# A change to a kernel

A Trainium2 kernel in raw Bass. Each change is traced through the code before it is run; then its result is given, and at the end why.

## The inputs

From the reference program:

~~~python
D_MODEL = 1024
BATCH = 1
SEQ = 256
DEPTH = 1
D_MIX = D_MODEL
GDN_HEADS = 4
GDN_HEAD_DIM = 128
GDN_WIDTH = GDN_HEADS * GDN_HEAD_DIM
CONV_WIDTH = 5
CHUNK = 64
SWA_HEADS = 8
SWA_HEAD_DIM = 64
SWA_WIDTH = SWA_HEADS * SWA_HEAD_DIM
DILATION_PATTERNS = ((128, 1), (512, 4), (2048, 16))
BAND_BLOCK = 64
REL_BUCKETS = 32
REL_MAX_DISTANCE = 1024
D_FF = 2816
EPS = 1e-6
NEG_BIG = -1e30
SPLITS = (3 * GDN_WIDTH, GDN_WIDTH, 2 * GDN_HEADS, 2 * GDN_HEADS, 3 * SWA_WIDTH)
N_IN = sum(SPLITS)
DEPTH_2 = 2
CTX_LEN = 256
GRID_W = 64
HALF = 0.5
N_ADA = 9
CONV_CH = 384
CONV_K = 31
N_HEADS = 8
Q_LORA = 384
KV_LORA = 256
QK_NOPE = 64
QK_ROPE = 32
V_DIM = 64
ROPE_AXIS = QK_ROPE // 2
ROPE_BASE = 10000.0
ATTN_SCALE = (QK_NOPE + QK_ROPE) ** -0.5
Q_BLOCK = 128
FOURIER_GROUPS = 4
FOURIER_GROUP_CH = 128
FOURIER_WIDTH = FOURIER_GROUPS * FOURIER_GROUP_CH
MIX_WIDTH = 2 * CONV_CH + Q_LORA + KV_LORA + QK_ROPE + FOURIER_WIDTH
N_BRANCH = 3
_drawn_inputs = setup_inputs
def setup_inputs(seed=0):
    out = dict(first_inputs(seed))
    for name, value in second_inputs(seed + 1).items():
        if name != "x":
            out[name + "_2"] = value
    return out
def setup_inputs(seed=0):
    import zlib
    import numpy as np
    out = dict(_drawn_inputs(seed))
    spreads = {}
    factors = {'ffn1_norm': 5.448,
     'mix_norm': 4.137,
     'gdn_norm_w': 6.761,
     'q_norm_w': 8.0,
     'k_norm_w': 8.0,
     'rel_bias': 3.091,
     'ffn2_norm': 7.583,
     'final_norm': 2.769,
     'ctx_2': 4.593,
     'g_ffn1_2': 8.0,
     'g_mix_2': 8.0,
     'b_dw_2': 33.544,
     'ln_g_conv_2': 44.355,
     'ln_b_conv_2': 47.88,
     'b_pw_conv_2': 31.231,
     'g_qnorm_2': 8.0,
     'w_uq_2': 2.726,
     'g_kvnorm_2': 8.0,
     'b_fourier_2': 34.124,
     'b_bgate_2': 23.101,
     'g_ffn2_2': 8.0,
     'g_final_2': 7.767}
    for name, (base, spread) in spreads.items():
        noise = np.random.default_rng([zlib.crc32(name.encode()), seed]).standard_normal(out[name].shape)
        drawn = base * np.exp(spread * noise) if base else spread * noise
        out[name] = jnp.asarray(drawn.astype(out[name].dtype))
    for name, factor in factors.items():
        out[name] = (out[name] * factor).astype(out[name].dtype)
    return out
~~~

## The kernel

This version passes the check below. Parts that the changes do not touch are left out, as marked.

~~~python
import math
from contextlib import ExitStack
from dataclasses import dataclass
import numpy as np
import concourse.bass as bass
from concourse import mybir
F32 = mybir.dt.float32
F32R = mybir.dt.float32r
ALU = mybir.AluOpType
ACT = mybir.ActivationFunctionType
AX = mybir.AxisListType.X
D, T, FF = 1024, 256, 2816
NF = FF // 128
EPS = 1e-6
UC = 1024
NR, NH, AHEAD = 4, 3, 2
# ... lines 17 to 25 left out
    at, out = 0, {}
# ... lines 27 to 77 left out
    def get(self):
        assert not all(self.held)
        while self.held[self.n % len(self.held)]:
            self.n += 1
        i = self.n % len(self.held)
        self.n += 1
        self.held[i] = True
        return Place(i, self.free[i])
# ... lines 86 to 90 left out
    def done(self, place, *events):
        self.free[place.i], self.held[place.i] = events, False
# ... lines 93 to 123 left out
        for _ in range(min(start, width - len(active))):
# ... lines 125 to 153 left out
def beside(main, *others):
    for _ in rounds((main, *others), 1 + len(others)):
        pass
class Plan:
    def __init__(self):
        self.steps, self.units, self.at = [], [], 0
        self.PS, self.TM, self.SM = Ring(8), Ring(7), Ring(8)
        self.SS, self.RB = Ring(1), Ring(2)
        self.view, self.lastU = "U0", None
# ... lines 163 to 167 left out
    def add(self, kind, **f):
        self.steps.append(Step(kind, **f))
    def weights(self, pieces):
        units, unit, n = [], [], 0
        for p in pieces:
            if n + p[3] > UC:
                units.append((n, unit))
                unit, n = [], 0
            unit.append((p, n))
            n += p[3]
        units.append((n, unit))
        out = []
        for n, unit in units:
            for i, (p, c) in enumerate(unit):
                out.append((len(self.units), c, p[3], i == len(unit) - 1))
            self.units.append((self.at, n, unit))
            self.at += 128 * n
        return tuple(out)
    def raw_only(self, u):
        return self.units[u][2][0][0][0][:3] == "adt"
    def with_splits(self):
        cut = [u for u in range(len(self.units)) if not self.raw_only(u)]
        place = {u: i for i, u in enumerate(cut)}
        steps, used, done, top, late = [], set(), 0, 0, []
        self.slot = {u: i % NH for u, i in place.items()}
        self.ring = {u: i % NR for u, i in place.items()}
        self.cut = cut
        self.rows = [u for u in range(len(self.units)) if self.raw_only(u)]
        self.over = {u: cut[i - NH] if i >= NH else None for u, i in place.items()}
        for s in self.steps:
            if s.kind == "fetch":
                turns = [s.u]
            elif s.kind == "ahead":
                turns = [top + 1]
            else:
                turns = sorted({wt[0] for wt in s.wts} & place.keys())
            for u in turns:
# ... lines 205 to 211 stand in the diff
            while late and (not late[0][0] or late[0][1] in turns and s.kind not in ("fetch", "ahead")):
                steps.append(Step("split_lo", u=late.pop(0)[1]))
            if s.kind not in ("fetch", "ahead"):
                steps.append(s)
                used |= {wt[0] for wt in s.wts if wt[3]}
# ... lines 217 to 219 left out
    def gemm(self, key, pieces, n, m=128, x=None, need=(), wts=None, b=None, **f):
        b = b or self.PS.get()
        self.add("gemm", key=key, wts=wts or self.weights(pieces), x=x or self.view, n=n, m=m, b=b, need=need, **f)
        if not x:
            self.lastU = ("mm", key)
        return b
    def fetch(self, pieces):
        wts = self.weights(pieces)
        self.add("fetch", u=wts[-1][0])
        return wts
    def pair(self, keys, wts, n, need):
        b, b2 = self.PS.get(), self.PS.get()
        self.add("pair", key=keys, wts=wts, x=self.view, n=n, b=b, b2=b2, need=need)
        self.lastU = ("mm", keys[1])
        self.add("ahead")
        return b, b2
    def begin(self, keys, pieces, order, need, first_st):
        wts, h = self.weights(pieces[0]), order[0]
        b, b2 = self.PS.get(), self.PS.get()
# ... lines 239 to 243 left out
        for _ in range(4):
            next(between, None)
        one = self.weights(pieces[1])
        b3 = self.gemm((keys[2], "first"), None, 256, wts=again(one), o=256 * h)
        for _ in between:
# ... lines 249 to 251 left out
        self.gemm(keys[2], None, 256, wts=one, b=b3, o=256 * h)
# ... lines 253 to 255 left out
        for m, wts in tiles:
# ... lines 257 to 260 left out
        for m, wts in tiles:
# ... lines 262 to 275 left out
        for _ in work:
# ... lines 277 to 282 left out
    def x_add(self, key, n, b, gate, o=0):
        self.add("x_add", key=key, n=n, o=o, b=b, arg=gate)
        self.PS.done(b, ("x_add", key))
    def ada(self, n, junk):
        for l, b in [next(self.adas) for _ in range(n)]:
            self.add("ada", key=(l, b), arg=(l, b) not in self.hold, wts=self.weights([(f"adt{l}", b, 0, 1024)]), need=junk[0].after + junk[1].after)
# ... lines 289 to 295 stand in the diff
            self.add("norm", key=(name, k), n=256, t=t, rb=rb, need=(wait_u,))
            if k:
                self.add("norm_lo", key=(name, k - 1), n=256, t=late)
                self.TM.done(late, ("ul", (name, k - 1)))
            late = t
            if k == 5:
# ... lines 302 to 308 stand in the diff
        for k in range(8):
            t = self.TM.get()
            self.add(kind, key=(name, k, h), n=256, o=256 * h, x=view, t=t, rb=rb, need=(wait_u,), arg=(l, i))
            if k:
                self.add("anorm_lo", key=(name, k - 1, h), n=256, o=256 * h, x=view, t=late, arg=(l, i))
                self.TM.done(late, ("ul", (name, k - 1, h)))
            late = t
            if k < 7:
                yield
        self.add("anorm_lo", key=(name, 7, h), n=256, o=256 * h, x=view, t=late, arg=(l, i))
        self.TM.done(late, ("ul", (name, 7, h)))
        yield
    def halves(self, name):
        return [tuple(("ul", (name, k, h)) for k in range(8)) for h in range(2)]
    def first_of(self, p):
        return [(p + x, k, 0, 128) for k in range(8) for x in "gu"]
# ... lines 325 to 341 stand in the diff
                self.ada(share(turns + 1) - share(turns), junk)
                turns += 1
        self.add("exp_table")
        stat = stat or Stat(self, p, n)
        for m in range(8 if n == 256 else 7):
            if m > 5 and beside:
                for _ in range(4):
                    next(beside)
# ... lines 350 to 355 stand in the diff
            self.TM.done(t, *([("ada_x", self.last_ada)] if self.last_ada else []))
# ... lines 357 to 383 stand in the diff
            yield from self.ada_half(*norm, 0, rb, "fnorm")
            for k in range(8):
                self.add("final1", key=k, rb=rb)
            self.RB.done(rb, ("final1", 7))
            self.RB.done(rc, ("nt", ("n10", 7, 1)))
        self.block2(self.begin_ffn("f10", (1, 0), self.halves("n10"), state))
    def block2(self, begun):
        olds = ("mm", ("f2", "d", 7))
        for l in range(2):
# ... lines 393 to 395 left out
            norm = (f"nm{l}", l, 1, self.lastU, "U0" if l else "U1")
# ... lines 397 to 400 left out
            norm = (f"n2{l}", l, 2, self.lastU, "U0" if l else "U1")
            self.view = norm[-1]
            if l:
# ... lines 404 to 408 left out
                keys = [(p, "g", 0), (p, "u", 0)]
                begun = dict(zip(keys, self.pair(keys, wts, n, self.halves(norm[0])[0])))
                olds = ("mm", (f"wout{l}", 7))
            else:
                wout = lambda m: [(f"wout{l}", k, 128 * m, 128) for k in range(8)]
                second = self.seam((f"wout{l}",), [(m, wout(m)) for m in (5, 6, 7)], f"Y{l}", (), (l, 1), stat, norm)
                begun = self.begin_ffn(p, (0, 1), self.halves(norm[0]), second)
                olds = ("mm", (f"wout{l}", 7, 1))
            stat = self.ffn(p, n, begun, (l, 2), (olds,))
            if not l:
                norm = ("n11", 1, 0, self.lastU, "U1")
                second = self.seam((p, "d"), [(7, self.down(p, 7))], p, (), (l, 2), stat, norm)
                begun = self.begin_ffn("f11", (0, 1), self.halves("n11"), second)
                olds = ("mm", (p, "d", 7, 1))
# ... lines 423 to 443 stand in the diff
        def conv_silu(g):
            while not set(range(4 * g, 4 * g + 4)) <= done:
                yield
            self.add("conv_silu", key=g)
            yield ("A", 1050),
            silued.add(g)
        def gate(h):
# ... lines 451 to 472 left out
        def decay():
            yield from PS.room(2)
            yield from TM.room()
            b, b2, t = PS.get(), PS.get(), TM.get()
# ... lines 477 to 503 left out
        def by_token(i, base, dst):
# ... lines 505 to 507 left out
            b = PS.get()
            self.add("tok_tr", key=(i, base), b=b)
            yield ("P", 1100),
            self.add("tok_out", key=(i, base), b=b, arg=dst, need=(old,))
            PS.done(b, ("tok_out", (i, base)))
            yield ("D", 680),
# ... lines 514 to 520 stand in the diff
            yield from PS.room()
            b2 = PS.get()
            self.add("qk_sum", key=j, t=t, t2=t2, b=b2)
            TM.done(t, ("qk_mm", j))
            PS.done(b2, ("qk_ln", j))
            yield ("P", 430), ("A", 410), ("A", 410)
# ... lines 527 to 531 left out
        def attn_v():
            yield from PS.room(2)
            b, b2 = PS.get(), PS.get()
# ... lines 535 to 576 left out
        def band_out(c):
            while not {2 * c, 2 * c + 1} <= oh:
                yield
            yield from PS.room()
            b = PS.get()
# ... lines 582 to 588 stand in the diff
        first_o, roots = {}, []
        self.add("gain_root")
        self.add("neg", x="UO")
        def delta(order, d):
            i = order if d == 0 else 1 - order
# ... lines 594 to 671 left out
        for _ in rounds([*[delta(o, d) for o in range(2) for d in range(2)], gates(), context()], 6):
# ... lines 673 to 681 left out
        wout = lambda ms, ks: [("wout", k, 128 * m, 128) for m in ms for k in ks]
        banks, need = {}, tuple(("ol", k // 2) if k < 4 else ("bl", k - 4) for k in range(8))
# ... lines 684 to 696 left out
        stat = Stat(self, "wout", 256)
        for m in range(8):
            if m % 2 == 0:
                wts = self.weights(wout((m, m + 1), range(4)))
            b = self.gemm(("wout", m), None, 256, x="UO", need=need, wts=wts[m % 2 * 4:m % 2 * 4 + 4], b=banks[m], start=False,
                          lag=7)
# ... lines 703 to 708 stand in the diff
        PS, TM, SM = self.PS, self.TM, self.SM
        win = lambda c: [(f"win{l}", k, c, 128) for k in range(8)]
        self.add("mix2_load", key=l, n=n, need=(old,))
        QR, KR, PT, AR = Ring(3), Ring(3), Ring(2), Ring(3)
        keys = [("cg", l, 0), ("ca", l, 0), ("cg", l, 1)]
        pieces = [[(f"win{l}", k, c, 128) for k in range(8) for c in (384, 0)], win(512)]
        ctx = iter(())
        if l:
            wts, b, b2 = self.weights(pieces[0]), PS.get(), PS.get()
# ... lines 718 to 721 left out
            first = dict(zip(keys, (b, b2)))
        else:
            first = self.begin(keys, pieces, (0, 1), need, second)
# ... lines 725 to 783 left out
        prepared, todo, krt, begun, gated = {}, {}, set(), [], {}
        def attention():
# ... lines 786 to 850 left out
            def soft(h, s):
# ... lines 852 to 854 left out
                k0, nk = (0, 512) if s == 0 else (256, 256)
# ... lines 856 to 942 left out
        def branch(i, x, wname, nk, done, alone, some=2):
# ... lines 944 to 979 left out
        stat = Stat(self, f"wout{l}", n)
# ... lines 981 to 986 left out
class Stat:
    def __init__(self, plan, name, n, kind="sq"):
        self.p, self.name, self.n, self.i, self.late, self.kind = plan, name, n, 0, None, kind
        self.w = 512 if kind == "sq2" else n
        self.ss, self.halves, self.ended = plan.SS.get(), {}, 0
    def add_(self, src, k, *need):
        p = self.p
        if self.i == 0:
            p.add(self.kind, key=(self.name, 0), n=self.n, x=src, arg=k, t=None, rb=self.ss, need=need)
        else:
            self.settle()
            t = p.TM.get()
            p.add(self.kind, key=(self.name, self.i), n=self.n, x=src, arg=k, t=t, need=need)
            self.late = t
        self.i += 1
# ... lines 1002 to 1008 left out
    def half(self, h, src, m, need):
        p = self.p
        self.settle()
        last, late = self.halves.get(h, (("sq_add", (self.name, self.i - 1)), None))
# ... lines 1013 to 1017 left out
        t, key = p.TM.get(), (self.name, m, h)
# ... lines 1019 to 1030 left out
    def rsqrt_half(self, h, count, rb=None):
        p, name = self.p, (self.name, h)
        last, (key, t) = self.halves[h]
        b = self.ones(name, last, ("sq", key), 256, 256 * h, t)
        rb = rb or p.RB.get()
# ... lines 1036 to 1042 left out
    def rsqrt(self, count, ring=None, o=0):
        p = self.p
        ring = ring or p.RB
        b, rb = self.whole(), ring.get()
        p.add("root", key=self.name, n=self.n, o=o, b=b, rb=rb, arg=(count, "TM" if ring is p.TM else "RB"))
        p.PS.done(b, ("st_ln", self.name))
        return Norm(rb.i, rb.after, self.name)
    def rsqrt_final(self):
        p = self.p
        b, rb = self.whole(), p.RB.get()
# ... lines 1053 to 1055 left out
def again(wts):
    return tuple((u, c, m, False) for u, c, m, _ in wts)
@dataclass(frozen=True)
class Norm(Place):
    name: object
DELTA = {"delta_mm": ("dl_e1", "dl_e2", "dl_e3", "dl_e4", "dl_kkm", "dl_kqm", "dl_tr", "dl_wt0", "dl_y1", "dl_pm", "dl_wm", "dl_wtm",
# ... lines 1062 to 1068 stand in the diff
    def __init__(self):
        self.count, self.value, self.sem = {}, {}, {}
    def up(self, event, *keys, by=1):
        name = SHARED.get(event, event)
        self.count[name] = self.count.get(name, 0) + by
        for k in keys:
            self.value[event, k] = self.count[name]
        return self.sem.get(name), by
    def landed(self, event, *keys):
        return self.up(event, *keys, by=16)
    def at(self, event, key):
        return SHARED.get(event, event), self.value[event, key] if self.sem else 1
# ... lines 1081 to 1087 left out
    def wait_ge(self, name, value):
        if self.seen.get(name, 0) < value:
            self.seen[name] = value
            if self.S.sem:
                self.eng.wait_ge(self.S.sem[name], value)
    def each(self, events):
        for name, key in events:
            self.wait_ge(*self.S.at(name, key))
# ... lines 1096 to 1104 left out
def program(plan, nc, stack, wstream, cols, consts, consts2, bias, xin, cvec, out):
    S = Signals()
    up, at, landed = S.up, S.at, S.landed
    def sb(name, shape, dt=F32, st=None):
        return (st or stack).enter_context(nc.sbuf_tensor(name, shape, dt))
    X = sb("X", [128, 8, 512])
    U = sb("U", [128, 2 * 4096 + 64], F32R)
# ... lines 1112 to 1122 left out
    w_raw = sb("w_raw", [128, NR, UC])
# ... lines 1124 to 1127 left out
    HI = {f"U{i}": U[:, 48 - 48 * i:4144 - 48 * i].rearrange("p (k t) -> p k t", k=8) for i in range(2)}
    LO = {f"U{i}": U[:, 4144 - 48 * i:8240 - 48 * i].rearrange("p (k t) -> p k t", k=8) for i in range(2)}
# ... lines 1130 to 1138 left out
        HI[name], LO[name] = sb(name + "H", shape, F32R, st), sb(name + "L", shape, F32R, st)
    hidden("f1", 256)
    with ExitStack() as st:
# ... lines 1142 to 1148 left out
        with ExitStack() as s2:
            CV = sb("CV", [128, 12, 260], F32, s2)
            QB = sb("QB", [128, 8, 256], F32, s2)
            VB = sb("VB", [128, 2, 512], F32, s2)
            BW = sb("BW", [128, 8, 384], F32, s2)
            PT1 = sb("PT", [128, 3, 2, 256], F32, s2)
            OT1 = sb("OT1", [128, 2, 512], F32, s2)
# ... lines 1156 to 1161 stand in the diff
    for l in range(2):
        n = 512 if l == 0 else 256
        ns = n // 256
        if l:
            hidden("f11", 512)
# ... lines 1167 to 1202 left out
    def col(name, k=0, n=1):
        return PC[:, COL[name][0] + k:COL[name][0] + k + n]
# ... lines 1205 to 1207 left out
    def PS(b, n=512, m=128):
        return banks[b.i][0:m, 0:n]
    def TM(t, n=512, m=128):
        return tmp[0:m, t.i, 0:n]
    def RB(rb, n=512, m=128, o=0):
        return ssb[0:m, 1 + rb.i, o:o + n]
# ... lines 1214 to 1227 left out
    def delta(key):
        order, d = key
# ... lines 1230 to 1258 left out
    def used(u):
        return at("ada" if plan.raw_only(u) else "mm", ("unit", u))
    def source(u):
        start, n, _ = plan.units[u]
        return bass.AP(tensor=wstream.tensor, offset=start, ap=[[n, 128], [1, n]])
    def tensor(pe):
        w = Waits(pe, S)
        for s in plan.steps:
# ... lines 1267 to 1512 left out
            elif k == "soft":
                l, h, s_, i = s.key
                QK, qs = M2[l]["QK"], 256 * s_ + 128 * i
                k0, nk = (0, 512) if s_ == 0 else (256, 256)
# ... lines 1517 to 1529 left out
            elif k == "pv":
                l, h, s_ = s.key
                k0, nk = (0, 512) if s_ == 0 else (256, 256)
# ... lines 1533 to 1568 left out
    def scalar(act):
        w, table = Waits(act, S), None
        for s in plan.steps:
# ... lines 1572 to 1611 left out
            elif k == "root":
                o = TM(s.rb, s.n) if s.arg[1] == "TM" else RB(s.rb, s.n, o=s.o)
                w.wait_ge(*at("st", s.key))
                w.each(s.rb.after)
                act.activation(o, PS(s.b, s.n), ACT.Ln, scale=1.0 / s.arg[0], bias=EPS).then_inc(*up("st_ln", s.key))
                w.wait_ge(*at("st_ln", s.key))
                act.activation(o, o, ACT.Exp, scale=-0.5).then_inc(*up("st_exp", s.key))
            elif k == "neg":
                w.wait_ge(*at("c1", 0))
                w.wait_ge(*at("cn", 0))
                act.activation(neg(s), ident, ACT.Copy, scale=-1e30)
                act.activation(HI[s.x][:, 0:2, :], two(CN[:, 0:512]), ACT.Copy).then_inc(*up("neg", 0))
            elif k == "gain_root":
                v = MODT[:, 296:304]
                w.wait_ge(*at("cols", 0))
                act.activation(v, col("final_norm", 0, 8), ACT.Square).then_inc(*up("gain_a", 0))
# ... lines 1628 to 1630 left out
                act.activation(v, v, ACT.Exp, scale=0.5).then_inc(*up("gain_root", 0))
            elif k == "roots":
                r = [RB(s.rb, 256, o=o) for o in (0, 256)]
                w.wait_ge(*at("st", s.key))
                w.each(s.rb.after)
                act.activation(r[1], PS(s.b)[:, 256:512], ACT.Ln, scale=1.0 / D, bias=EPS * EPS).then_inc(*up("st_ln", s.key))
                w.wait_ge(*at("st_ln", s.key))
                act.activation(r[1], r[1], ACT.Exp, scale=-0.5).then_inc(*up("st_exp", s.key))
# ... lines 1639 to 1644 stand in the diff
                act.activation(HI[s.x][:, s.key[1], 0:s.n], TM(s.t, s.n), ACT.Copy).then_inc(*up("uh", s.key))
            elif k in ("anorm", "fnorm"):
                (l, i), (_, j, h) = s.arg, s.key
                w.wait_ge(*at("nt", s.key))
                w.each(s.need)
                act.activation(HI[s.x][:, j, s.o:s.o + 256], TM(s.t, 256), ACT.Identity,
# ... lines 1651 to 1668 stand in the diff
                               scale=col("conv_w", 5 * s.key)).then_inc(*up("tap0", s.key))
            elif k == "conv_silu":
                v = CQ[:, 4 * s.key:4 * s.key + 4, :]
                for j in range(4 * s.key, 4 * s.key + 4):
                    w.wait_ge(*at("tap", (j, 4)))
                act.activation(v, v, ACT.Silu).then_inc(*up("conv_silu", s.key))
            elif k == "gate_in":
                w.wait_ge(*at("mm", ("in", 12 + s.key)))
                w.each(s.need)
                act.activation(ZG[:, s.key, :], PS(s.b, 256), ACT.Copy).then_inc(*up("gate_in", s.key))
            elif k == "gate_silu":
                w.wait_ge(*at("gate_in", 3))
                act.activation(ZG[:], ZG[:], ACT.Silu).then_inc(*up("gate_silu", 0))
            elif k == "decay_tr":
                w.wait_ge(*at("mm", "decay"))
                w.each(s.t.after)
                act.activation(TM(s.t)[0:16, 0:256], PS(s.arg)[0:16, 0:256], ACT.Copy).then_inc(*up("decay_f", 0))
            elif k == "decay_exp":
# ... lines 1687 to 1689 left out
                act.activation(GAI[2], GAI[1], ACT.Exp, scale=-1.0).then_inc(*up("dec_e", 1))
# ... lines 1691 to 1695 left out
                act.activation(GAI[4], AB(s.b)[:, :, 8:16], ACT.Exp, scale=-1.0).then_inc(*up("dec_e", 3))
# ... lines 1697 to 1733 left out
            elif k == "band_o":
# ... lines 1735 to 1738 left out
                for i in range(2):
                    e = act.activation(OT1[:, i, 64 * h:64 * h + 64], PS(s.b)[:, 64 * i:64 * i + 64], ACT.Copy,
                                       scale=SM(s.sm, 6 + i, 7 + i))
# ... lines 1742 to 1805 left out
            elif k == "lat":
# ... lines 1807 to 1809 left out
                act.activation(HI[f"{x.upper()}{l}"][:, j, :], PS(s.b, s.n), ACT.Copy,
                               scale=col(f"{s.arg}{l}", j)).then_inc(*up("lat_hi", s.key))
# ... lines 1812 to 1838 left out
            elif k == "soft_o":
# ... lines 1840 to 1842 left out
                for i, sm in enumerate(s.arg):
                    w.wait_ge(*at("soft_r", (*s.key, i)))
                    e = act.activation(by_token(l, 2 * s_ + i)[:, 64 * h:64 * h + 64], PS(s.b)[:, 64 * i:64 * i + 64], ACT.Copy,
                                       scale=SM(sm, 3, 4))
# ... lines 1847 to 1860 left out
            elif k == "four_z":
                w.wait_ge(*at("mm", ("fz", *s.key)))
                w.each(s.t.after)
                act.activation(TM(s.t, s.n), PS(s.b, s.n), ACT.Copy).then_inc(*up("four_z", s.key))
            elif k == "four_o":
# ... lines 1866 to 1868 left out
                act.activation(HI[f"FO{l}"][:, j, :], PS(s.b, s.n), ACT.Copy).then_inc(*up("fo_hi", s.key))
            elif k == "bgate":
                l, m, i = s.key
                w.wait_ge(*at("mm", ("bg", l, m, i)))
                w.each(s.t.after)
                act.activation(TM(s.t, s.n), PS(s.b, s.n), ACT.Sigmoid,
                               bias=col(f"b_bg{l}", 8 * i + m)).then_inc(*up("bgate", s.key))
            elif k == "branch" and s.key[2] == 0:
                l, m, i = s.key
                w.wait_ge(*at("y_sum", (l, m)))
                act.activation(HI[f"Y{l}"][:, m, :], TM(s.t, s.n), ACT.Copy).then_inc(*up("yh", (l, m)))
    def vector(dve):
        w = Waits(dve, S)
        for s in plan.steps:
            k = s.kind
            if k == "ada":
                (l, b), u = s.key, s.wts[0][0]
                slot = plan.rows.index(u) % 2
                raw = w_ada[:, slot, :]
# ... lines 1888 to 1896 left out
            elif k == "split_lo":
                u, n = s.u, plan.units[s.u][1]
                w.wait_ge(*at("w_hi", u))
                dve.tensor_tensor(w_lo[:, plan.slot[u], 0:n], w_raw[:, plan.ring[u], 0:n],
                                  w_hi[:, plan.slot[u], 0:n].bitcast(F32), ALU.subtract).then_inc(*up("w_lo", u))
            elif k == "sq_add":
                o = ssb[:, 0, s.o:s.o + s.n]
# ... lines 1904 to 1909 stand in the diff
                w.each(s.t.after)
                dve.scalar_tensor_tensor(out=TM(s.t, s.n), in0=X[:, s.key[1], 0:s.n], scalar=col(s.key[0], s.key[1]),
                                         in1=RB(s.rb, s.n), op0=ALU.mult, op1=ALU.mult).then_inc(*up("nt", s.key))
            elif k == "norm_lo":
                w.wait_ge(*at("uh", s.key))
                dve.tensor_tensor(LO[s.x][:, s.key[1], 0:s.n], TM(s.t, s.n), HI[s.x][:, s.key[1], 0:s.n].bitcast(F32),
                                  ALU.subtract).then_inc(*up("ul", s.key))
            elif k in ("anorm", "fnorm"):
                (l, i), (_, j, h), c = s.arg, s.key, slice(s.o, s.o + 256)
                w.wait_ge(*at("st_exp", s.rb.name))
# ... lines 1920 to 1926 left out
                dve.scalar_tensor_tensor(out=TM(s.t, 256), in0=X[:, j, c], scalar=gain, in1=root, op0=ALU.mult,
                                         op1=ALU.mult).then_inc(*up("nt", s.key))
            elif k == "anorm_lo":
                (l, i), (_, j, h), c = s.arg, s.key, slice(s.o, s.o + 256)
                w.wait_ge(*at("uh", s.key))
                dve.scalar_tensor_tensor(
                    out=LO[s.x][:, j, c], in0=TM(s.t, 256), scalar=MOD[:, l, 24 * i + j, h:h + 1],
                    in1=HI[s.x][:, j, c].bitcast(F32), op0=ALU.add, op1=ALU.subtract).then_inc(*up("ul", s.key))
# ... lines 1935 to 1942 stand in the diff
            elif k == "x_add":
                w.wait_ge(*at("mm", s.key))
                m = s.key[1] if s.key[1] != "d" else s.key[2]
                if s.arg is None:
                    dve.scalar_tensor_tensor(out=X[:, m, 0:s.n], in0=PS(s.b, s.n), scalar=0.5, in1=X[:, m, 0:s.n],
                                             op0=ALU.mult, op1=ALU.add).then_inc(*up("x_add", s.key))
                else:
                    l, i = s.arg
                    for o in range(0, s.n, 256):
                        h, c = (s.o + o) // 256, slice(s.o + o, s.o + o + 256)
                        dve.scalar_tensor_tensor(
                            out=X[:, m, c], in0=PS(s.b)[:, c],
                            scalar=DER[:, l, 3 + i, m, h:h + 1], in1=X[:, m, c], op0=ALU.mult,
                            op1=ALU.add).then_inc(*up("x_add", s.key))
            elif k == "x_add1":
                m = s.key[1]
                w.wait_ge(*at("mm", s.key))
                dve.tensor_tensor(X[:, m, 0:256], X[:, m, 0:256], PS(s.b, 256), ALU.add).then_inc(*up("x_add", s.key))
            elif k == "derive":
# ... lines 1962 to 1965 left out
                w.wait_ge(*at("cols", 0))
# ... lines 1967 to 1974 left out
                if s.key == (0, 0):
                    w.wait_ge(*at("der", s.key))
                    dve.tensor_tensor(MODT[:, 288:296], DER[:, 0, 0, :, 0:1].rearrange("p k v -> p (k v)"),
                                      col("final_norm", 0, 8), ALU.mult).then_inc(*up("gains", 0))
# ... lines 1979 to 2107 left out
                    dve.tensor_copy(SD[d], PS(s.b)).then_inc(*up("dl_s", s.key))
# ... lines 2109 to 2111 left out
                        dve.tensor_copy(OS[:, :, ck], h4(PS(s.b))).then_inc(*up("dl_os", s.key))
                    else:
                        w.wait_ge(*at("dl_os", s.arg))
                        dve.tensor_tensor(OS[:, :, ck], OS[:, :, ck], h4(PS(s.b)), ALU.add).then_inc(*up("dl_os", s.key))
# ... lines 2116 to 2268 left out
    def gpsimd(pool):
        w = Waits(pool, S)
        for s in plan.steps:
            k = s.kind
            if k == "mix1_load":
                w.each(s.need)
                pool.memset(CV[:, :, 0:2], 0.0)
                pool.memset(CV[:, :, 258:260], 0.0).then_inc(*up("cv_pad", 1))
# ... lines 2277 to 2306 left out
            elif k == "mix2_load":
                l, VC = s.key, M2[s.key]["VC"]
                w.each(s.need)
                pool.memset(VC[:, :, :, 0:15], 0.0)
                pool.memset(VC[:, :, :, 271:286], 0.0).then_inc(*up("vc_pad", (l, 1)))
# ... lines 2312 to 2322 stand in the diff
        for i, u in enumerate(plan.rows[:2]):
            sp.dma_start(w_ada[:, i, :], source(u)).then_inc(*landed(f"a{i}", u))
        more, rows = plan.cut[NR:], plan.rows[2:]
        for s in plan.steps:
            if s.kind == "split_lo" and more:
                u = more.pop(0)
                w.wait_ge(*at("w_lo", s.u))
                sp.dma_start(w_raw[:, plan.ring[u], 0:plan.units[u][1]], source(u)).then_inc(*landed(f"w{plan.ring[u]}", u))
            elif s.kind == "ada" and s.arg and rows:
# ... lines 2332 to 2334 left out
                sp.dma_start(w_ada[:, i, :], source(u)).then_inc(*landed(f"a{i}", u))
            elif s.kind == "rows" and rows:
                w.each(s.need)
                for u in (rows.pop(0), rows.pop(0)):
                    i = plan.rows.index(u) % 2
                    sp.dma_start(w_ada[:, i, :], source(u)).then_inc(*landed(f"a{i}", u))
        for k in range(8):
            w.wait_ge(*at("final2", k))
            sp.dma_start(out[:, 256 * k:256 * k + 256], X[:, k, 0:256]).then_inc(*landed("out", k))
# ... lines 2344 to 2347 left out
    with nc.Block() as block:
        @block.sync
        def _(eng):
            sync(eng)
        @block.scalar
        def _(eng):
            scalar(eng)
        @block.vector
        def _(eng):
            vector(eng)
        @block.gpsimd
        def _(eng):
            gpsimd(eng)
        @block.tensor
        def _(eng):
            tensor(eng)
def host_arrays(inputs):
# ... lines 2365 to 2382 left out
    plan = Plan()
    units, total = plan.units, plan.at
    stream = np.empty(total, np.float32)
    for at, n, ps in units:
# ... lines 2387 to 2392 left out
    c1 = {"ffn1_norm": fm(a["ffn1_norm"][0]), "mix_norm": fm(a["mix_norm"][0]), "ffn2_norm": fm(a["ffn2_norm"][0]),
# ... lines 2394 to 2407 left out
    cols = np.empty((128, ncol), np.float32)
    for name, (at, n) in COL.items():
# ... lines 2410 to 2431 left out
~~~

## The check

Each version is built for the chip and then run in the instruction-level simulator with its race detector on. The run must end, and the outputs must be finite and agree with the reference within bounds. A version can fail by a data race, a semaphore race, a deadlock, NaN or inf, wrong values, a read of memory that it has not written, or a refusal by the build. The simulator fills memory that was never written with NaN and refuses most reads of bytes that still belong to an earlier tile. The race detector takes semaphore waits and drains, with what follows from them, as order. Queue order serves between TensorE's matmuls and transposes, except in the row-tile case below; on another engine it does not order a compute instruction's write after an earlier compute instruction's read, whatever the distance. It also counts as data races, when nothing orders them, two engines on one PSUM bank and 32-partition quadrant, reads included; two matmuls from different row tiles of one tiling mode into one bank and quadrant; and two Pool instructions in which different Q7 cores both read or both write the same 16 partitions, the cores being counted from each operand's start partition. A wait on an engine's compute instruction covers its earlier compute instructions. Most reads of SBUF or PSUM bytes last written under another tensor's name are refused, padding included.

## Change 1, to the kernel above

~~~diff
--- before.py
+++ after.py
@@ -205,7 +205,7 @@
                 used |= {wt[0] for wt in s.wts if wt[3] and wt[0] < u}
                 at = place[u] if u in place else place[top] + 1
                 top = max(top, u) if s.kind != "ahead" else top
-                while done < min(at + AHEAD + 1, len(cut)) and (done < NH or cut[done - NH] in used):
+                while done < min(at + (s.n if s.kind == "fetch" and s.n else AHEAD + 1), len(cut)) and (done < NH or cut[done - NH] in used):
                     steps.append(Step("split_hi", u=cut[done]))
                     late.append([s.lag, cut[done]])
                     done += 1
@@ -289,7 +289,18 @@
             self.last_ada = (l, b)
             if b % 24 == 23:
                 self.add("derive", key=(l, b // 24))
-    def norm_to_u(self, name, rb, wait_u):
+    def raw(self, name, view, k, *need):
+        self.add("raw", key=(name, k), x=view, need=need)
+    def raw_begin(self, name, view, keys, wts, stat):
+        need = tuple(("ul", ("raw", name, k)) for k in range(8))
+        b = [self.PS.get() for _ in range(4)]
+        f = dict(x=view, n=256, need=need)
+        self.add("pair", key=(), wts=wts[0][:8], b=b[0], b2=b[1], **f)
+        rb = stat.rsqrt(D)
+        self.add("pair", key=keys[:2], wts=wts[0][8:], k0=4, b=b[0], b2=b[1], **f)
+        self.add("pair", key=keys[2:], wts=wts[1], b=b[2], b2=b[3], **f)
+        return rb, dict(zip(keys, b))
+    def norm_to_u(self, name, rb, wait_u, *done):
         late = None
         for k in range(8):
             t = self.TM.get()
@@ -302,7 +313,7 @@
                 self.add("ahead")
         self.add("norm_lo", key=(name, 7), n=256, t=late)
         self.TM.done(late, ("ul", (name, 7)))
-        self.RB.done(rb, ("nt", (name, 7)))
+        self.RB.done(rb, ("nt", (name, 7)), *done)
         return tuple(("ul", (name, k)) for k in range(8))
     def ada_half(self, name, l, i, wait_u, view, h, rb, kind="anorm"):
         late = None
@@ -325,17 +336,20 @@
     def begin_ffn(self, p, order, need, first_st):
         return self.begin([(p, "g", 0), (p, "u", 0), (p, "g", 1)],
                           [self.first_of(p), [(p + "g", k, 128, 128) for k in range(8)]], order, need, first_st)
+    def second_of(self, p):
+        return [(p + x, k, 128, 128) for k in range(8) for x in "gu"]
     def down(self, p, m):
         return [(p + "d", k, 128 * m, 128) for k in range(NF)]
-    def ffn(self, p, n, begun, gate, old, stat=None, beside=None):
+    def ffn(self, p, n, begun, gate, old, stat=None, beside=None, raw=None, rb=None, need=()):
         turns, share = 0, lambda i: min(i * ADA[p] // ADAS[p], ADA[p])
         junk = self.TM.take(5, 6)
         for j in range(NF):
-            g, u = (begun.get((p, x, j)) or self.gemm((p, x, j), [(p + x, k, 128 * j, 128) for k in range(8)], n)
-                    for x in "gu")
+            g, u = (begun.get((p, x, j)) or self.gemm((p, x, j), [(p + x, k, 128 * j, 128) for k in range(8)], n,
+                                                               need=need if j == 2 else ()) for x in "gu")
             t = self.TM.get()
-            self.add("ffn_h", key=(p, j), n=n, b=g, b2=u, t=t, need=old)
-            self.PS.done(g, ("silu", (p, j)))
+            late = rb if j < 2 else None
+            self.add("ffn_h", key=(p, j), n=n, b=g, b2=u, t=t, need=old, rb=late)
+            self.PS.done(g, ("g_r" if late else "silu", (p, j)))
             self.PS.done(u, ("hm", (p, j)))
             self.TM.done(t, ("hl", (p, j)))
             if j:
@@ -350,6 +364,8 @@
             b = self.gemm((p, "d", m), self.down(p, m), n, x=p, need=tuple(("hl", (p, k)) for k in range(NF)))
             self.x_add((p, "d", m), n, b, gate)
             stat.add_("X", m, ("x_add", (p, "d", m)))
+            if raw:
+                self.raw(*raw, m, ("x_add", (p, "d", m)))
             self.ada(share(turns + 1) - share(turns), junk)
             turns += 1
         for t in junk:
@@ -357,27 +373,33 @@
         return stat
     def whole(self):
         self.add("load")
+        wts = [self.weights(self.first_of("f1")), self.weights(self.second_of("f1"))]
+        for k in range(4):
+            self.raw("ffn1_norm", "UO", k, ("x", 0))
+        self.add("fetch", u=wts[0][0][0], n=1)
+        for k in range(4, 8):
+            self.raw("ffn1_norm", "UO", k, ("x1", 0))
+        self.add("fetch", u=wts[0][-1][0])
         stat = Stat(self, "x", 256)
         for k in range(8):
-            stat.add_("X", k, ("x", 0))
-        wts = self.fetch(self.first_of("f1"))
-        rb = stat.rsqrt(D)
-        need = self.norm_to_u("ffn1_norm", rb, None)
+            stat.add_("X", k, ("x" if k < 4 else "x1", 0))
+        rb, begun = self.raw_begin("ffn1_norm", "UO", [("f1", x, j) for j in range(2) for x in "gu"], wts, stat)
+        need = self.norm_to_u("ffn1_norm", rb, None, ("hm", ("f1", 1)))
         self.add("cs")
-        keys = [("f1", "g", 0), ("f1", "u", 0)]
-        stat = self.ffn("f1", 256, dict(zip(keys, self.pair(keys, wts, 256, need))), None, ())
-        wts = self.fetch([("win", k, 128 * j, 128) for k in range(8) for j in range(2)])
-        rb = stat.rsqrt(D)
-        need = self.norm_to_u("mix_norm", rb, self.lastU)
-        rc, stat = self.mix1(wts, need)
-        wts = self.fetch(self.first_of("f2"))
-        rb = stat.rsqrt(D)
-        need = self.norm_to_u("ffn2_norm", rb, self.lastU)
-        keys = [("f2", "g", 0), ("f2", "u", 0)]
-        begun = dict(zip(keys, self.pair(keys, wts, 256, need)))
+        stat = self.ffn("f1", 256, begun, None, (), raw=("mix_norm", "UO"), rb=rb, need=need)
+        pieces = [[("win", k, 128 * (j + i), 128) for k in range(8) for i in range(2)] for j in (0, 2)]
+        wts = [self.weights(pieces[0]), self.weights(pieces[1])]
+        self.add("fetch", u=wts[0][-1][0])
+        rb, first = self.raw_begin("mix_norm", "UO", [("in", j) for j in range(4)], wts, stat)
+        need = self.norm_to_u("mix_norm", rb, self.lastU, ("conv_r", 3))
+        rc, stat = self.mix1(first, rb, need)
+        wts = [self.weights(self.first_of("f2")), self.weights(self.second_of("f2"))]
+        self.add("fetch", u=wts[0][-1][0])
+        rb, begun = self.raw_begin("ffn2_norm", "UR", [("f2", x, j) for j in range(2) for x in "gu"], wts, stat)
+        need = self.norm_to_u("ffn2_norm", rb, self.lastU, ("hm", ("f2", 1)))
         norm = ("n10", 0, 0, ("mm", ("f2", "u", NF - 1)), "U1")
         stat = Stat(self, "f2", 256, "sq2")
-        stat = self.ffn("f2", 256, begun, None, (("mm", ("wout", 7)),), stat, self.ada_half(*norm, 1, rc))
+        stat = self.ffn("f2", 256, begun, None, (("mm", ("wout", 7)),), stat, self.ada_half(*norm, 1, rc), rb=rb, need=need)
         self.view = "U1"
         def state():
             rb = stat.rsqrt_final()
@@ -423,21 +445,20 @@
         rb = stat.rsqrt(D)
         for k in range(8):
             self.add("final2", key=k, rb=rb)
-    def mix1(self, wts, need):
+    def mix1(self, first, rb, need):
         self.add("mix1_load", need=(("mm", ("f1", "d", 7)),))
         win = lambda c, m=128: [("win", k, c, m) for k in range(8)]
         PS, TM, SM = self.PS, self.TM, self.SM
         PT = Ring(3)
-        first = self.pair([("in", 0), ("in", 1)], wts, 256, need)
         done, silued, qk, kv, qn, vb = set(), set(), [], [], set(), []
         old, split, oh = ("mm", ("f1", "d", 7)), (("A", 1050), ("D", 1250)), set()
         def conv(j):
-            if j > 1:
+            if j > 3:
                 yield from PS.room()
-            b = first[j] if j < 2 else self.gemm(("in", j), win(128 * j), 256)
-            self.add("conv_in", key=j, b=b, need=(old,))
-            PS.done(b, ("conv_in", j))
-            yield split + (("P", 2750), ("A", 380))
+            b = first["in", j] if j < 4 else self.gemm(("in", j), win(128 * j), 256)
+            self.add("conv_in", key=j, b=b, need=(old,), rb=rb if j < 4 else None)
+            PS.done(b, ("conv_in" if j > 3 else "conv_r", j))
+            yield split + (("P", 2750), ("A", 380)) if j > 3 else (("D", 420),)
             self.add("conv_taps", key=j, need=(old,))
             yield ("A", 500), ("D", 1940)
             done.add(j)
@@ -514,7 +535,7 @@
         def attn_qk(j):
             yield from PS.room(2)
             yield from TM.room(2)
-            b = self.gemm(("qk", j), win(2064 + 128 * j), 256)
+            b = self.gemm(("qk", j), win(2064 + 128 * j), 256, need=() if j else need)
             t, t2 = TM.get(), TM.get()
             self.add("qk_sq", key=j, b=b, t=t)
             yield split + (("P", 2750), ("A", 400))
@@ -582,7 +603,7 @@
             self.add("band_out", key=c, b=b, x="UO")
             PS.done(b, ("bl", c))
             yield ("P", 540), ("A", 300), ("D", 420)
-        order = "c0 c1 q0 q4 v b0 b1 o0 c2 c3 q1 q5 b2 b3 o1 c4 c5 c6 c7 s0 s1 q2 q6 b4 b5 o2 u0 u1 u2 u3 k0 k1 q3 q7 b6 b7 o3 c8 c9 c10 c11 s2 d w0 w1 g0 g1"
+        order = "c0 c1 c2 c3 q0 q4 v b0 b1 o0 q1 q5 b2 b3 o1 c4 c5 c6 c7 s0 s1 q2 q6 b4 b5 o2 u0 u1 u2 u3 k0 k1 q3 q7 b6 b7 o3 c8 c9 c10 c11 s2 d w0 w1 g0 g1"
         kinds = dict(c=conv, g=gate, q=attn_qk, b=band, o=band_out, s=conv_silu, u=unit, k=lambda i: by_token(i, 4, "K"),
                      w=lambda i: by_token(i, 8, "V"))
         paced([attn_v() if t == "v" else decay() if t == "d" else kinds[t[0]](int(t[1:])) for t in order.split()])
@@ -703,6 +724,7 @@
             self.add("x_add1", key=("wout", m), n=256, b=b)
             PS.done(b, ("x_add", ("wout", m)))
             stat.add_("X", m, ("x_add", ("wout", m)))
+            self.raw("ffn2_norm", "UR", m, ("x_add", ("wout", m)))
         return roots[0], stat
     def mix2(self, l, n, second, need, old):
         ns = n // 256
@@ -1062,7 +1084,7 @@
                       "dl_vnm", "dl_sm", "dl_o"),
          "delta_act": ("dl_x", "dl_y", "dl_cols", "dl_q", "dl_uu", "dl_w0", "dl_yy", "dl_p", "dl_wt", "dl_vn"),
          "delta_dve": ("dl_g", "dl_gq", "dl_t", "dl_it", "dl_i", "dl_p0", "dl_w", "dl_vb",
-                       "dl_s", "dl_os"),
+                       "dl_s", "dl_os", "conv_r", "g_r", "h_r"),
          "delta_pool": ("dl_ul", "dl_kb", "dl_kd")}
 SHARED = {event: sem for sem, events in DELTA.items() for event in events}
 class Signals:
@@ -1156,6 +1178,9 @@
             CB = sb("CB", [128, 128 + 768], F32, s2)
         GT_ = sb("GDN", [128, 4, 7, 512], F32, st)
     bd, mult, amask = CB[:, 0:128], CB[:, 128:512], CB[:, 512:896]
+    with ExitStack() as st:
+        sb("URgap", [128, 11616], F32, st)
+        HI["UR"], LO["UR"] = sb("URH", [128, 8, 256], F32R, st), sb("URL", [128, 8, 256], F32R, st)
     hidden("f2", 256)
     hidden("f10", 512)
     M2 = []
@@ -1639,6 +1664,11 @@
                 act.activation(r[0], PS(s.b)[:, 0:256], ACT.Ln, scale=1.0 / D, bias=EPS).then_inc(*up("st_l1", s.key))
                 w.wait_ge(*at("st_l1", s.key))
                 act.activation(r[0], r[0], ACT.Exp, scale=-0.5).then_inc(*up("st_r1", s.key))
+            elif k == "raw":
+                w.wait_ge(*at("cols", 0))
+                w.each(s.need)
+                act.activation(HI[s.x][:, s.key[1], 0:256], X[:, s.key[1], 0:256], ACT.Copy,
+                               scale=col(*s.key)).then_inc(*up("uh", ("raw", *s.key)))
             elif k == "norm":
                 w.wait_ge(*at("nt", s.key))
                 w.each(e for e in s.need if e)
@@ -1651,18 +1681,22 @@
                                bias=MOD[:, l, 24 * i + j, h:h + 1]).then_inc(*up("uh", s.key))
             elif k == "ffn_h":
                 p, j = s.key
-                w.wait_ge(*at("mm", (p, "g", j)))
-                w.each(s.t.after)
-                act.activation(TM(s.t, s.n), PS(s.b, s.n), ACT.Silu).then_inc(*up("silu", s.key))
+                if s.rb:
+                    w.wait_ge(*at("g_r", s.key))
+                    act.activation(TM(s.t, s.n), TM(s.t, s.n), ACT.Silu).then_inc(*up("silu", s.key))
+                else:
+                    w.wait_ge(*at("mm", (p, "g", j)))
+                    w.each(s.t.after)
+                    act.activation(TM(s.t, s.n), PS(s.b, s.n), ACT.Silu).then_inc(*up("silu", s.key))
                 w.wait_ge(*at("hm", s.key))
                 w.each(s.need)
                 act.activation(HI[p][:, j, :], TM(s.t, s.n), ACT.Copy).then_inc(*up("hh", s.key))
-            elif k == "conv_in":
+            elif k == "conv_in" and not s.rb:
                 w.wait_ge(*at("mm", ("in", s.key)))
                 w.each(s.need)
                 act.activation(CV[:, s.key, 2:258], PS(s.b, 256), ACT.Copy).then_inc(*up("conv_in", s.key))
             elif k == "conv_taps":
-                w.wait_ge(*at("conv_in", s.key))
+                w.wait_ge(*at("conv_in" if s.key > 3 else "conv_r", s.key))
                 w.wait_ge(*at("cv_pad", 1))
                 w.each(s.need)
                 act.activation(CQ[:, s.key, :], CV[:, s.key, 0:256], ACT.Copy,
@@ -1904,6 +1938,17 @@
                 w.wait_ge(*at("sq", s.key))
                 w.each(s.need)
                 dve.tensor_tensor(o, o, TM(s.t, s.n), ALU.add).then_inc(*up("sq_add", s.key))
+            elif k == "raw":
+                w.wait_ge(*at("uh", ("raw", *s.key)))
+                w.each(s.need)
+                dve.scalar_tensor_tensor(out=LO[s.x][:, s.key[1], 0:256], in0=X[:, s.key[1], 0:256], scalar=col(*s.key),
+                                         in1=HI[s.x][:, s.key[1], 0:256].bitcast(F32), op0=ALU.mult,
+                                         op1=ALU.subtract).then_inc(*up("ul", ("raw", *s.key)))
+            elif k == "conv_in" and s.rb:
+                w.wait_ge(*at("mm", ("in", s.key)))
+                w.wait_ge(*at("st_exp", s.rb.name))
+                w.each(s.need)
+                dve.tensor_tensor(CV[:, s.key, 2:258], PS(s.b, 256), RB(s.rb, 256), ALU.mult).then_inc(*up("conv_r", s.key))
             elif k == "norm":
                 w.wait_ge(*at("st_exp", s.rb.name))
                 w.wait_ge(*at("cols", 0))
@@ -1935,8 +1980,16 @@
             elif k == "ffn_h":
                 p, j = s.key
                 h = TM(s.t, s.n)
+                if s.rb:
+                    w.wait_ge(*at("mm", (p, "g", j)))
+                    w.wait_ge(*at("st_exp", s.rb.name))
+                    w.each(s.t.after)
+                    dve.tensor_tensor(h, PS(s.b, s.n), RB(s.rb, s.n), ALU.mult).then_inc(*up("g_r", s.key))
                 w.wait_ge(*at("silu", s.key))
                 w.wait_ge(*at("mm", (p, "u", j)))
+                if s.rb:
+                    dve.tensor_tensor(h, h, RB(s.rb, s.n), ALU.mult).then_inc(*up("h_r", s.key))
+                    w.wait_ge(*at("h_r", s.key))
                 dve.tensor_tensor(h, h, PS(s.b2, s.n), ALU.mult).then_inc(*up("hm", s.key))
                 w.wait_ge(*at("hh", s.key))
                 dve.tensor_tensor(LO[p][:, j, :], h, HI[p][:, j, :].bitcast(F32), ALU.subtract).then_inc(*up("hl", s.key))
@@ -2312,11 +2365,16 @@
     def sync(sp):
         w = Waits(sp, S)
         xs = xin.rearrange("p (c t) -> p c t", c=8)
-        sp.dma_start(X[:, :, 0:256], xs[:, :, 0:256]).then_inc(*landed("x", 0))
+        def weight_in(u):
+            sp.dma_start(w_raw[:, plan.ring[u], 0:plan.units[u][1]], source(u)).then_inc(*landed(f"w{plan.ring[u]}", u))
+        sp.dma_start(X[:, 0:4, 0:256], xs[:, 0:4, 0:256]).then_inc(*landed("x", 0))
         sp.dma_start(PC[:, 0:ncol], cols).then_inc(*landed("cols", 0))
+        weight_in(plan.cut[0])
+        sp.dma_start(X[:, 4:8, 0:256], xs[:, 4:8, 0:256]).then_inc(*landed("x1", 0))
+        weight_in(plan.cut[1])
         sp.dma_start(C1[:], consts[:, 0:256]).then_inc(*landed("c1", 0))
-        for u in plan.cut[:NR]:
-            sp.dma_start(w_raw[:, plan.ring[u], 0:plan.units[u][1]], source(u)).then_inc(*landed(f"w{plan.ring[u]}", u))
+        for u in plan.cut[2:NR]:
+            weight_in(u)
         sp.dma_start(CS[:].rearrange("p v k -> p (v k)"), bass.AP(tensor=cvec.tensor, offset=0, ap=[[0, 128], [1, 2048]])).then_inc(
             *landed("cvec", 0))
         sp.dma_start(X[:, :, 256:512], xs[:, :, 256:512]).then_inc(*landed("x2", 0))
~~~

### Trace

1. Hunks in order.
- `with_splits`: a fetch may carry its own reach `s.n`.
- New `raw` and `raw_begin`; `norm_to_u` takes extra release events for the RB slot.
- `ffn` gains `raw`, `rb`, `need`; `g_r` may release the g bank; `second_of` is new.
- `whole`: raw operands go into "UO" (f1, mix) and "UR" (f2); four banks are begun per stage.
- `mix1`: conv 0..3 read raw banks; `qk` 0 takes `need`; c2 and c3 move forward.
- `DELTA`: `conv_r`, `g_r`, `h_r` join `delta_dve`.
- `program`: `URgap`, `URH`, `URL` are allocated.
- scalar and vector: `raw`, the scaled `ffn_h`, the scaled `conv_in`.
- sync: X arrives in two DMAs, `x` and `x1`; two weight DMAs move among them.

2. Is the arithmetic equivalent? The raw operand is X·w, so banks hold g and u without the factor r. DVE does `h = PS(g)·RB`, ACT applies Silu in place, then DVE does `h·RB` and `h·PS(u)`. That gives silu(g·r)·(u·r), which is the normalised result. For conv, `PS·RB` lands in `CV[:, j, 2:258]`, the same place as the old copy. HI is the rounded X·w, and LO is `X*w - HI`, so the split is kept.

3. Weight units, first trips. `first_of("f1")` has 16 pieces of 128 columns, so with UC = 1024 it fills units 0 and 1; `second_of` fills 2 and 3. `wts[0][:8]` is k = 0..3 for g and u, all of unit 0; the rest, with `k0=4`, is unit 1. The second list is alternating g, u at columns 128, which matches keys (g,1), (u,1).
- Fetch u=0, n=1: `done < 1`, so unit 0 is split.
- Fetch u=1: the limit is 4, but `done < NH` stops at 3 because unit 0 is not used. Units 1 and 2 are split.
- Pair 1 marks unit 0 used. Pair 2 (at = 1) splits unit 3. Pair 3 splits 4 and then 5; split 5 waits on unit 2, read by pair 3 itself.

4. Can that last wait close a cycle? ACT holds split 5 until PE ends unit 2. PE's pair 3 needs splits 2 and 3 and the raw `ul` events, all issued earlier on ACT and DVE. The `root` step lies before pair 2 in the plan, so its ACT work precedes split 5. The ones matmul needs squares already issued. No later ACT step feeds pair 3, hence no cycle. The `ahead` at k == 5 splits unit 6, which waits on unit 3, also in pair 3. The pair handler's use of `k0` and of `key=()` is in lines left out, so nothing is rested on it.

5. The input DMAs. `raw` k = 0..3 waits `("x", 0)`, k = 4..7 waits `("x1", 0)`, each a semaphore with a single DMA of 16, so the full count means landed. DVE repeats `w.each(s.need)` and takes `cols` through the `uh` wait on ACT. The squares take "x" or "x1" likewise. Does the later `norm` read X[:,4..7] without a wait on x1? It waits `st_exp`, which follows the ones matmul over all eight squares. The w DMAs keep one semaphore per ring slot, `cut[0]`, `cut[1]`, then `cut[2:NR]`: still each slot once.

6. `delta_dve` now carries `conv_r`, `g_r`, `h_r`. Could increments from another engine mix in? All three are `dve` instructions, and `up` numbers them in the DVE's own program order, so a value names one instruction. ACT waiting on `g_r` sees all earlier increments too.

7. `ffn_h` for j = 0: DVE waits `mm`, `st_exp` and `s.t.after` before writing TM; ACT waits `g_r`, runs Silu, increments `silu`; DVE waits `silu`, then `h_r`, then waits `h_r` before `hm`. The Trainium skill's page on VectorE warns that DRAIN does not protect a same-engine read; the explicit `h_r` wait serves that. Each DVE instruction has at most one PSUM input, as the skill's PSUM page requires. Bank g is released on `g_r`, its only reader; bank u on `hm`. For j ≥ 2, `late` is None and the old path runs.

8. RB lifetime. The slot's release lists `nt` 7 and `hm (f1,1)`; DVE's reads in `g_r`, `h_r` for j = 0, 1 all precede that `hm`. For mix, `conv_r 3` is issued after 0, 1, 2, since c0..c3 add their step on first entry. The next writer takes `s.rb.after`, so the root waits. Ring of 2: f1 takes 0, mix 1, the root returned by `mix1` 0, f2 1; none is planned while held.

9. PE and the normalised view. j = 2 carries `need` for g and u, and PE order covers j > 2. In mix1, `qk` 0 carries it; c0..c3 issue no gemm, so q0 is the first reader of U0. `lastU` is not set by raw pairs, which is right: they read UO or UR, while the last U0 reader before the mix norm is still f1's u gemm.

10. WAR on UO. The mix raw write on ACT waits `x_add (f1,d,m)`, which DVE issued after `mm`, which PE completed after the f1 pairs. `neg` writes `HI["UO"][:, 0:2, :]` with no wait on the mix pairs. Is it ordered? Earlier in ACT's program come waits such as `mm ("in", 4)` from later gemms, which complete after those pairs. `band_out` follows the same chain.

11. Does UO share bytes with the f1 hidden buffers, which are live while mix raw is written? UO's definition lies in lines left out. If it overlapped, raw m = 0 would race with PE's f1 reads for d 1..7. The printed lines do not show it; this stays open.

12. UR. `URgap` is 11616·4 = 46464 bytes; f2's HI and LO, if shaped 22×256 each, are 45056 bytes, so UR lies beyond from the same base. It ends at 62848, below f10's 90112, so space grows by nothing. Each block of UR is written before PE reads it. Its write waits `x_add (wout,m)`, after `ol` and `bl`, so the mix1 tenants are finished. f10's later write takes `olds`, the mm of f2 d 7, after PE's UR reads.

13. Conv taps: ACT waits `conv_r` for keys up to 3 and `cv_pad`; `old` guards CV. Any DVE wait by the name `conv_in` is in left-out lines; the printed chain is through `tap0`.

14. Weighing: no printed line yields a fault. The riskiest new access is the raw write to UO during f1's down gemms; WAR with the earlier pairs is closed by `self.raw(*raw, m, ("x_add", (p, "d", m)))`, while its placement is unseen. A pass is forecast, with a data race as the alternative.

Verdict before the run: it passes the check (chance of passing: 75 in 100).

### Result

The version passed the check. It also gave the right result on a Trainium2 chip.

## Why change 1 passed

A near version read memory that it had not written, or went out of bounds:

~~~text
RuntimeError: Attempt to read data for sbuf tensor U (id: 7) accessed memory that's uninitialized
~~~

From that version to this one:

~~~diff
--- before.py
+++ after.py
@@ -341,10 +341,10 @@
     def down(self, p, m):
         return [(p + "d", k, 128 * m, 128) for k in range(NF)]
-    def ffn(self, p, n, begun, gate, old, stat=None, beside=None, raw=None, rb=None):
+    def ffn(self, p, n, begun, gate, old, stat=None, beside=None, raw=None, rb=None, need=()):
         turns, share = 0, lambda i: min(i * ADA[p] // ADAS[p], ADA[p])
         junk = self.TM.take(5, 6)
         for j in range(NF):
-            g, u = (begun.get((p, x, j)) or self.gemm((p, x, j), [(p + x, k, 128 * j, 128) for k in range(8)], n)
-                    for x in "gu")
+            g, u = (begun.get((p, x, j)) or self.gemm((p, x, j), [(p + x, k, 128 * j, 128) for k in range(8)], n,
+                                                               need=need if j == 2 else ()) for x in "gu")
             t = self.TM.get()
             late = rb if j < 2 else None
@@ -385,20 +385,20 @@
             stat.add_("X", k, ("x" if k < 4 else "x1", 0))
         rb, begun = self.raw_begin("ffn1_norm", "UO", [("f1", x, j) for j in range(2) for x in "gu"], wts, stat)
-        self.norm_to_u("ffn1_norm", rb, None, ("hm", ("f1", 1)))
+        need = self.norm_to_u("ffn1_norm", rb, None, ("hm", ("f1", 1)))
         self.add("cs")
-        stat = self.ffn("f1", 256, begun, None, (), raw=("mix_norm", "UO"), rb=rb)
+        stat = self.ffn("f1", 256, begun, None, (), raw=("mix_norm", "UO"), rb=rb, need=need)
         pieces = [[("win", k, 128 * (j + i), 128) for k in range(8) for i in range(2)] for j in (0, 2)]
         wts = [self.weights(pieces[0]), self.weights(pieces[1])]
         self.add("fetch", u=wts[0][-1][0])
         rb, first = self.raw_begin("mix_norm", "UO", [("in", j) for j in range(4)], wts, stat)
-        self.norm_to_u("mix_norm", rb, self.lastU, ("conv_r", 3))
-        rc, stat = self.mix1(first, rb)
+        need = self.norm_to_u("mix_norm", rb, self.lastU, ("conv_r", 3))
+        rc, stat = self.mix1(first, rb, need)
         wts = [self.weights(self.first_of("f2")), self.weights(self.second_of("f2"))]
         self.add("fetch", u=wts[0][-1][0])
         rb, begun = self.raw_begin("ffn2_norm", "UR", [("f2", x, j) for j in range(2) for x in "gu"], wts, stat)
-        self.norm_to_u("ffn2_norm", rb, self.lastU, ("hm", ("f2", 1)))
+        need = self.norm_to_u("ffn2_norm", rb, self.lastU, ("hm", ("f2", 1)))
         norm = ("n10", 0, 0, ("mm", ("f2", "u", NF - 1)), "U1")
         stat = Stat(self, "f2", 256, "sq2")
-        stat = self.ffn("f2", 256, begun, None, (("mm", ("wout", 7)),), stat, self.ada_half(*norm, 1, rc), rb=rb)
+        stat = self.ffn("f2", 256, begun, None, (("mm", ("wout", 7)),), stat, self.ada_half(*norm, 1, rc), rb=rb, need=need)
         self.view = "U1"
         def state():
@@ -446,5 +446,5 @@
         for k in range(8):
             self.add("final2", key=k, rb=rb)
-    def mix1(self, first, rb):
+    def mix1(self, first, rb, need):
         self.add("mix1_load", need=(("mm", ("f1", "d", 7)),))
         win = lambda c, m=128: [("win", k, c, m) for k in range(8)]
@@ -536,5 +536,5 @@
             yield from PS.room(2)
             yield from TM.room(2)
-            b = self.gemm(("qk", j), win(2064 + 128 * j), 256)
+            b = self.gemm(("qk", j), win(2064 + 128 * j), 256, need=() if j else need)
             t, t2 = TM.get(), TM.get()
             self.add("qk_sq", key=j, b=b, t=t)
~~~

The change takes the wait on the normalised view away from the first matmuls of each stage. The raw pairs read "UO" or "UR" and carry only raw `ul` events as their `need`, so PE order after them says nothing about U0. The first U0 reader is now a later gemm: `(p, "g", 2)` in f1 and f2, and by the printed order `qk` 0 in mix1.

Meanwhile the norm must wait for `st_exp`, then go through DVE, ACT and DVE again. Two things hold it right: `need=need if j == 2 else ()` in `ffn`, and `need=() if j else need` in `attn_qk`. `norm_to_u` returns all eight `ul` events. Each `ul` follows `uh`, so both halves are written. Later gemms follow in TensorE order.

The near version discards that return value and gives these gemms no `need`. The simulator then refused a read of tensor U as uninitialized. The message names no instruction; the reader is likely the f1 gemm for j = 2, since U0 has no earlier writer in the printed plan. In mix1 and f2 the same omission would let PE read the previous stage's U0 or a mixture (not run).

The trace in hindsight. The forecast was right. Step 9 decided it: it saw that the raw pairs read UO or UR and named `need` at j = 2 and at `qk` 0 as what guards U0's first readers. Step 14 nevertheless ranked the raw write to UO as the riskiest access; the near run failed at U.

The unit splits of step 3 and the byte sums of step 12 (46464, 62848, 90112) recount the same.

The pass settles step 11's doubt about UO's placement for the checked run. Several closings rested on unseen lines: the pair handler (step 4, which said so), the pacing of c0 to c3 and q0 (steps 8 and 9), the root taken in `mix1` (step 8) and the hidden buffers' shape (step 12, marked as an assumption).

To carry over. When the first consumers of a buffer are moved to another buffer, find the new first reader of the old one in each stage and check that it carries the wait on the writer which the moved instructions used to supply.
